# A change to a kernel

A Trainium2 kernel in raw Bass. Each change is traced through the code before it is run; then its result is given, and at the end why.

## The inputs

From the reference program:

~~~python
D_MODEL = 1024
BATCH = 1
SEQ = 512
DEPTH = 2
DEC_BATCH = 8
DEC_SEQ = 4
PAST_LEN = 2048
PAGE_SIZE = 128
N_AB_LAYERS = (DEPTH + 1) // 2
N_C_LAYERS = DEPTH // 2
A_HEADS = 8
A_HEAD_DIM = 64
A_WIDTH = A_HEADS * A_HEAD_DIM
Q_BLOCK = 128
B_WIDTH = D_MODEL // 2
B_CONV = 3
AB_IN_WIDTH = 3 * A_WIDTH + A_HEADS + 3 * B_WIDTH
AB_OUT_WIDTH = A_WIDTH + B_WIDTH
C_HEADS = 8
C_KEY_DIM = 128
C_VAL_DIM = 128
C_QK_WIDTH = C_HEADS * C_KEY_DIM
C_V_WIDTH = C_HEADS * C_VAL_DIM
C_CONV = 4
C_CONV_WIDTH = 2 * C_QK_WIDTH + C_V_WIDTH
C_IN_WIDTH = C_CONV_WIDTH + C_V_WIDTH + 2 * C_HEADS
C_CHUNK = 64
D_FF = 2816
NORM_EPS = 1e-6
DT_MIN = 1e-3
DT_MAX = 1e-1
kernel_name = 'fox_shortconv_gdn_macaron_decode_step'
~~~

The reference program's inputs, by name, type and shape:

~~~text
x_prompt: float32 [1, 512, 1024]
x_sample: float32 [8, 4, 1024]
cache_a_k: float32 [1, 160, 128, 8, 64]
cache_a_v: float32 [1, 160, 128, 8, 64]
cache_a_logf: float32 [1, 160, 128, 8]
page_table: int32 [8, 16]
state_b_conv: float32 [1, 8, 2, 512]
state_c_conv: float32 [1, 8, 3, 3072]
state_c_S: float32 [1, 8, 8, 128, 128]
norm_g: float32 [2, 6, 1024]
ffn_w_gate: float32 [2, 2, 1024, 2816]
ffn_w_up: float32 [2, 2, 1024, 2816]
ffn_w_down: float32 [2, 2, 2816, 1024]
ab_w_in: float32 [1, 1024, 3080]
ab_b_f: float32 [1, 8]
ab_conv_w: float32 [1, 3, 512]
ab_w_out: float32 [1, 1024, 1024]
c_w_in: float32 [1, 1024, 4112]
c_conv_w: float32 [1, 4, 3072]
c_a_log: float32 [1, 8]
c_dt_bias: float32 [1, 8]
c_norm_w: float32 [1, 128]
c_w_out: float32 [1, 1024, 1024]
~~~

## The kernel

This version passes the check below. Parts that the changes do not touch are left out, as marked.

~~~python
from contextlib import ExitStack
import numpy as np
import concourse.bass as bass
from concourse import mybir
from concourse.alu_op_type import AluOpType as ALU
F32 = mybir.dt.float32
F32R = mybir.dt.float32r
I32 = mybir.dt.int32
ACT = mybir.ActivationFunctionType
AX = mybir.AxisListType
P = 128
D_MODEL = 1024
KD = D_MODEL // P
SEQ = 512
DEC_B = 8
DEC_S = 4
NS = DEC_B * DEC_S
T = SEQ + NS
TH = T // 2
PT = SEQ // P
D_FF = 2816
KF = D_FF // P
DEPTH = 2
EPS = 1e-6
KU = KF // 2
RAW = 4
MAGIC = 0x5F3759DF
A_HEADS = 8
A_DIM = 64
A_WIDTH = A_HEADS * A_DIM
NP = A_HEADS // 2
PAGE = 128
PAGES = 2048 // PAGE
B_WIDTH = D_MODEL // 2
B_CONV = 3
MB = B_WIDTH // P
NEG = -1e30
TINY = 1e-15
KR = 8
GP = 4
C_HEADS = 8
C_CONV = 4
GH = 4
# ... lines 44 to 93 left out
PRIMED = 2
PRIMED_SEMS = ("hidden_ready", "o_decode_ready", "y_accumulated", "conv_ready", "conv_acc")
SUBLAYERS = [("ffn", 0, 0), ("ab", 0, 0), ("ffn", 0, 1), ("ffn", 1, 0), ("c", 1, 0), ("ffn", 1, 1)]
def build(nc, io, subs=SUBLAYERS):
    stack = ExitStack()
    with stack:
        sems = {}
        def sem(name):
            if name not in sems:
                sems[name] = stack.enter_context(nc.semaphore(name))
            return sems[name]
        top = [0]
        nth = {}
        for both, even, odd in STAGES.values():
# ... lines 108 to 110 left out
        def reached(name):
            engine = [x for x in STAGES if name in sum(STAGES[x], ())][0]
            passed.append(engine)
            assert passed.count(engine) == nth[name], name
            return 1
        def place(name, shape, dt, at=None):
            size = int(np.prod(shape[1:])) * 4
            off = top[0] if at is None else at
            if at is None:
                top[0] += (size + 31) // 32 * 32
            return nc.alloc_sbuf_tensor_at(name, shape, dt, offset=base + off), off
        base = nc.sbuf_base if not callable(nc.sbuf_base) else nc.sbuf_base()
        base = (base + 31) // 32 * 32
        xT, _ = place("xT", [P, KD, T], F32)
        hd_hi, at_hd = place("hd_hi", [P, KD, T], F32R)
        hd_lo, _ = place("hd_lo", [P, KD, T], F32R)
        h_hi, at_h = place("h_hi", [P, KF, T], F32R)
        h_lo, _ = place("h_lo", [P, KF, T], F32R)
        raw, at_w = place("w_raw", [P, RAW, KU * P], F32)
        w_hi, _ = place("w_hi", [P, 2, KU * P], F32R)
        w_lo, _ = place("w_lo", [P, 2, KU * P], F32R)
        scr, at_scr = place("scratch", [P, 4, T], F32)
        ident, _ = place("ident", [P, P], F32)
        ones, _ = place("ones", [P, P], F32)
        gains, _ = place("gains", [P, DEPTH * 6 * KD], F32)
        rb, at_rb_free = place("rstd_rows", [P, T], F32)
        small, _ = place("small", [P, 64], F32)
        primer, _ = place("primer", [1, len(PRIMED_SEMS)], F32)
        y_ffn, _ = place("y_ffn", [P, KD, T], F32, at=at_hd)
        y_mix, _ = place("y_mix", [P, KD, T], F32, at=at_h)
        causal, _ = place("causal", [P, P], F32)
        before, _ = place("pages_before", [P, P], F32)
        same_b, _ = place("same_sample", [P, DEC_B], F32)
        fold, _ = place("fold_quarters", [P, NS], F32)
        new_mask, _ = place("new_key_mask", [NS, NS], F32)
        k_rows_s, at_krs = place("k_rows_sample", [NS, A_WIDTH], F32)
        small2, _ = place("c_small_2", [P, 104], F32)
        proj, _ = place("ab_proj", [P, 24, T], F32, at=at_h)
        at_free = [at_h + 24 * T * 4]
        def ab(name, shape, dt=F32, at=None):
            t, off = place(name, shape, dt, at=at_free[0] if at is None else at)
            if at is None:
                at_free[0] += (int(np.prod(shape[1:])) * 4 + 31) // 32 * 32
            return t, off
        at_free[0] = at_h + 12 * T * 4 + PAGES * A_WIDTH * 4
        k_rows = [ab("k_rows", [P, PT, P], at=at_h + 24 * T * 4 + i * SEQ * 4)[0] for i in range(NP - 1)]
        at_over = at_free[0]
        aug_q, _ = ab("aug_q", [P, SEQ])
        aug_k, _ = ab("aug_k", [P, SEQ])
        v_rows, at_vr = ab("v_rows", [P, NP, PT, P])
        k_rows.append(ab("k_rows", [P, PT, P])[0])
        probs, at_probs = ab("probs", [P, 2, SEQ])
        probs_t, at_probs_t = ab("probs_turned", [P, 2, SEQ])
        logf_t, _ = ab("logf_by_head", [A_HEADS, T])
        cum, _ = ab("cum_by_head", [A_HEADS, T])
        ck_past, _ = ab("cum_past", [P, A_HEADS, P])
        v_rows_s, _ = ab("v_rows_sample", [NS, A_WIDTH])
        k_new, _ = ab("k_new", [P, NP, NS])
        q_dec, _ = ab("q_decode", [P, NP, NS])
        cq_rows, _ = ab("cum_query_rows", [P, A_HEADS, NS])
        o_dec, _ = ab("o_decode", [P, NP, NS])
        lf_rows, _ = ab("logf_rows", [P, PT + 1, A_HEADS])
        b_tail, _ = ab("b_tail", [P, MB, 2 + DEC_B * 2])
        assert at_free[0] <= at_h + 2 * KF * T * 4, at_free[0] - at_h - 2 * KF * T * 4
        seg, _ = ab("segment_ones", [A_HEADS, T], at=at_vr)
        b_rows, _ = ab("b_state_rows", [DEC_B * 2, B_WIDTH], at=at_vr + T * 4)
        bw_rows, _ = ab("b_weight_rows", [B_CONV * MB, P], at=at_vr + T * 4 + B_WIDTH * 4)
# ... lines 178 to 188 stand in the diff
                 for slot, (x, n) in enumerate((("biases_0", 256), ("biases_1", 256), ("new_biases", 256), ("q_now", 160)))]
        bias_dec = [t[:, :].rearrange("p (g n) -> p g n", n=NS) for t in spare[0:2]]
        bias_new, q_now = spare[2][0:NS, :], spare[3][:, :]
        q_diag = q_now.rearrange("p (q x) -> p q x", x=NS + 8)
        o_rows = scr[:, 3, 0:A_WIDTH]
        tiny_ab, _ = place("ab_small", [P, 8 * NS + 128], F32)
# ... lines 195 to 202 left out
        row_max = [tiny_ab[:, 120 + q:121 + q] for q in range(2)]
# ... lines 204 to 213 left out
        qkv, _ = place("c_qkv", [P, 24, T], F32, at=at_h)
        z_t, _ = place("c_z", [P, 8, T], F32, at=at_h + 24 * T * 4)
        at_free[0] = at_h + 32 * T * 4
        incl, _ = ab("incl", [P, P])
        later, _ = ab("later", [P, P])
        halves_m, _ = ab("half_masks", [P, LEVELS, P])
        incl_s, _ = ab("incl_sample", [P, P])
        same_s, _ = ab("same_sample_tokens", [P, P])
        own_blocks, _ = ab("own_blocks", [P, GH, DEC_B])
        own_b, _ = ab("own_sample", [P, DEC_B])
        own_head, _ = ab("own_head", [P, GH])
        c_w, _ = ab("c_conv_weights", [P, 96])
# ... lines 226 to 228 left out
        hist_rows, _ = ab("c_state_rows", [24, 3072], at=at_s0)
        cw_rows, _ = ab("c_weight_rows", [96, P], at=at_s0 + 12288)
        conv_acc, _ = ab("conv_acc", [P, 2, 3 + SEQ + 7 * DEC_B], at=at_s0)
        tail, _ = ab("c_tail", [P, 24, 27], at=at_s0 + 4608)
        hist, _ = ab("c_history", [P, 24 * 24], at=at_s0 + 12800)
        s_all1, _ = ab("states_1", [P, GH, DEC_B, P], at=at_h + 16 * T * 4)
        s_all = (s_all0, s_all1)
        s_turned, _ = ab("states_turned", [P, 8, GH, P], at=at_h)
        tail_rows = [ab(f"tail_rows_{x}", [27, 1024], at=at_s0 + at)[0] for x, at in enumerate((0, 7200, 11296))]
        ba_t, _ = ab("ba_by_feature", [P, T], at=at_stage_s)
# ... lines 239 to 264 left out
        square_s, _ = place("square_samples", [P, 16, NS], F32, at=hd_slots[15])
# ... lines 266 to 276 left out
        k_rows_sq, _ = place("k_square_rows", [P, SEQ], F32, at=scr_slots[0])
        q_rows_sq, _ = place("q_square_rows", [P, SEQ], F32, at=homes[0]["kd1"])
        vec, _ = place("norms", [P, 9, 36], F32)
# ... lines 280 to 282 left out
        c_small, _ = place("c_small", [P, 512], F32, at=at_krs)
# ... lines 284 to 299 left out
        rows_p, _ = place("rows_prompt", [P, PT, D_MODEL], F32, at=at_h)
        rows_s, _ = place("rows_sample", [NS, D_MODEL], F32, at=at_h + PT * D_MODEL * 4)
        gain_rows, _ = place("gain_rows", [DEPTH * 6 * KD, P], F32, at=at_h + (PT + 1) * D_MODEL * 4)
        at_row = at_h + (PT + 2) * D_MODEL * 4
        row_squares, _ = place("row_squares", [P, PT + 1, D_MODEL], F32, at=at_row)
        row_diag, _ = place("row_diag", [P, T], F32, at=at_row + 5 * D_MODEL * 4)
        row_small, _ = place("row_small", [P, 3, 8], F32, at=at_row + 6 * D_MODEL * 4)
        ps = stack.enter_context(nc.psum_tensor("ps", [P, 8, 512], F32))
# ... lines 308 to 311 left out
        def half(h):
# ... lines 313 to 317 left out
        gemms = {}
# ... lines 319 to 325 left out
        def rows(w):
# ... lines 327 to 333 left out
        def plain(w, at=0):
# ... lines 335 to 358 left out
        def nk_of(n):
            for name in order:
                g = gemms[name]
                if g["n0"] <= n < g["end"]:
                    return g["nk"]
            return 0
        def sp_unit(e, g, i, j):
            n = g["first"] + j
            slot = n % RAW
            if n >= RAW or not isinstance(i, int):
                e.wait_ge(sem("w_lo_ready"), i * 4 + (n - RAW + 1))
            opens = g["lead"] is not None and isinstance(i, int) and i == 0 and j == 0
            e.dma_start(raw[:, slot, 0:g["nk"] * P].rearrange("p (k n) -> p k n", n=P),
                        g["lead"] if opens else g["source"](i, j)).then_inc(sem(f"w_raw{slot}"), 16)
        def sp_gemm(e, g, only=None, after=0):
            start = after
            if g["lead"] is not None and not after:
                n = g["n0"]
                if n >= RAW:
                    e.wait_ge(sem("w_lo_ready"), n - RAW + 1)
                e.dma_start(raw[:, n % RAW, 0:KD * P].rearrange("p (k n) -> p k n", n=P),
                            g["source"](0, 0)).then_inc(sem(f"w_raw{n % RAW}"), 16)
            if only is not None:
                for i in only:
                    for j in range(4):
                        sp_unit(e, g, i, j)
                return
            if g["first"] < RAW and not after:
                for j in range(4):
                    sp_unit(e, g, 0, j)
                start = 1
            with e.Fori(start, g["quads"]) as i:
                for j in range(4):
                    sp_unit(e, g, i, j)
        def act_split(e, n, i, nk):
            if not nk:
                return
            e.wait_ge(sem(f"w_raw{n % RAW}"), i * 16 + 16 * (n // RAW + 1))
            if n >= 2:
                e.wait_ge(sem("unit_done"), i * 4 + (n - 1))
            e.copy(w_hi[:, n % 2, 0:nk * P], raw[:, n % RAW, 0:nk * P]).then_inc(sem("w_hi_ready"), 1)
        def dve_split(e, n, i, nk):
            if not nk:
                return
            e.wait_ge(sem("w_hi_ready"), i * 4 + (n + 1))
            e.tensor_tensor(w_lo[:, n % 2, 0:nk * P], raw[:, n % RAW, 0:nk * P],
                            w_hi[:, n % 2, 0:nk * P].bitcast(F32), ALU.subtract).then_inc(sem("w_lo_ready"), 1)
# ... lines 406 to 411 left out
        def pe_unit(e, n, i, nk, x_hi, x_lo, k0, bank, first, last, after=None, ahead=None):
            e.wait_ge(sem("w_lo_ready"), i * 4 + (n + 1))
# ... lines 414 to 438 left out
                    e.wait_ge(sem("w_lo_ready"), n + 1)
# ... lines 440 to 466 left out
            e.wait_ge(sem("vector_stage"), nth["row_diag_ready"])
# ... lines 468 to 567 left out
                        e.wait_ge(sem("vector_stage"), nth["hist_out"])
# ... lines 569 to 658 left out
                        e.wait_ge(sem("w_lo_ready"), n + 1)
# ... lines 660 to 677 left out
        def act_y(e, g, y, s, pre):
# ... lines 679 to 682 left out
            def whole(i, j):
                n = g["first"] + j
                act_split(e, n + 2, i, g["nk"])
                if per == 4 or j % 2:
# ... lines 687 to 689 left out
                    if isinstance(i, int) and i == 0 and t == 0:
                        to = scr[:, 2, :]
                    else:
                        to = scr[:, t % 2, :]
# ... lines 694 to 810 left out
                            ).then_inc(sem("vector_stage"), reached("row_diag_ready"))
# ... lines 812 to 906 left out
            e.wait_ge(sem(name), count[key])
# ... lines 908 to 918 stand in the diff
            return g // 8, g % 2, (g % 8) // 2
# ... lines 920 to 929 stand in the diff
        flat_b = scr[:, :, :].rearrange("p a t -> p (a t)")
        ext_b, acc_b = flat_b[:, 0:W + 2], flat_b[:, 2 * T:2 * T + W + 2]
        def pool_ab(e):
# ... lines 933 to 954 left out
            if gemms["ab_qkv"]["n0"]:
                e.wait_ge(sem("unit_done"), gemms["ab_qkv"]["n0"])
# ... lines 957 to 979 left out
                                ).then_inc(sem("biases"), 1)
            e.wait_ge(sem("vector_stage"), nth["gates_out"])
            to = bias_new.rearrange("p (b h t) -> p b h t", h=A_HEADS, t=DEC_S)
# ... lines 983 to 986 left out
                            ALU.add).then_inc(sem("biases"), 1)
# ... lines 988 to 1000 left out
                              ).then_inc(sem("conv_b_ext"), 1)
# ... lines 1002 to 1014 left out
            e.wait_ge(sem("vector_stage"), nth["conv_b_done"])
            e.wait_ge(sem("kv_stored"), 2 * 16 * NP)
# ... lines 1017 to 1030 left out
        def sp_ab(e):
# ... lines 1032 to 1035 left out
            if gemms["ab_qkv"]["n0"]:
                e.wait_ge(sem("unit_done"), gemms["ab_qkv"]["n0"])
# ... lines 1038 to 1045 left out
            e.wait_ge(sem("vector_stage"), nth["logf_rows_ready"])
# ... lines 1047 to 1052 left out
            for name, first, t in (("a_v_prompt", 0, [v_rows[:, i] for i in range(NP)]), ("a_k_prompt", NP, k_rows)):
                dst = io[name].rearrange("l b (c p) h d -> p (l b c) (h d)", p=P)
                for i in range(NP):
                    e.wait_ge(sem(f"rows_out{i % 2}"), (first + i) // 2 + 1)
                    e.dma_start(dst[:, :, i * P:(i + 1) * P], t[i][:, :, :]).then_inc(sem("kv_stored"), 16)
            for x, (name, t) in enumerate((("a_k_sample", k_rows_s), ("a_v_sample", v_rows_s))):
                e.wait_ge(sem(f"rows_out{x}"), NP + 1)
# ... lines 1060 to 1077 stand in the diff
                for g in range(KR, PAGES):
                    load_key_page(b, g)
# ... lines 1080 to 1083 left out
            e.wait_ge(sem("scalar_stage"), nth["b_tail_out"])
            e.dma_start(io["b_conv_prompt"].rearrange("l b j d -> (l b j) d"), b_out_rows[0:2, :]).then_inc(sem("stored"), 16)
            e.dma_start(io["b_conv_sample"].rearrange("l b j d -> (l b j) d"), b_out_rows[2:2 + 2 * DEC_B, :]
                        ).then_inc(sem("stored"), 16)
# ... lines 1088 to 1093 stand in the diff
            pe_head(e, at, ((g["n0"], 0), (g["n0"] + 1, 6)))
            def gate_pieces(u):
# ... lines 1096 to 1103 left out
                    e.wait_ge(sem("vector_stage"), nth["page_totals"])
# ... lines 1105 to 1108 left out
                    e.wait_ge(sem("vector_stage"), nth["pages_cumulated"])
# ... lines 1110 to 1112 left out
                    e.wait_ge(sem("vector_stage"), nth["cumulated"])
# ... lines 1114 to 1120 left out
            def row_set(x):
# ... lines 1122 to 1125 left out
                if x >= NP:
                    e.wait_ge(sem(f"rows_out{x % 2}"), (x - NP) // 2 + 1)
# ... lines 1128 to 1131 left out
                else:
                    for i in range(NP):
                        tile = (NP if x == 2 * NP else 2 * NP) + i
                        mm = e.transpose(ps[0:NS, 4 + x % 2, i * P:(i + 1) * P], proj[:, tile, SEQ:T], ident[:, :])
# ... lines 1136 to 1148 stand in the diff
                         ).then_inc(sem("scores_ready"), 1)
            def turn(t):
                i, a, c = step(t)
# ... lines 1152 to 1166 stand in the diff
                if t < STEPS:
                    scores(t)
                if 0 <= t - 2 < STEPS:
                    turn(t - 2)
                if t >= 3:
                    pv(t - 3)
# ... lines 1173 to 1190 left out
                pe_unit(e, g["first"] + 12 + v, 0, KD, hd_hi, hd_lo, 0, ab_bank(12 + v), True, True, among)
            def page_turn(b, g):
# ... lines 1193 to 1221 stand in the diff
                                  start=True, stop=True)
                mm.then_inc(sem("new_scored"), 1)
# ... lines 1224 to 1229 left out
            def value_pages(b, pages):
# ... lines 1231 to 1233 left out
                for g in pages:
# ... lines 1235 to 1237 left out
                    e.matmul(ps[j * NS:(j + 1) * NS, 5, :], p_dec[:, g, :], v_page[:, g, :], start=g < 4,
                             stop=j > 0 and g >= PAGES - 4).then_inc(sem("v_page_used"), 1)
            def new_values(b, last=False):
                e.matmul(ps[0:NS, 5, :], p_new, v_rows_s[:, :], start=False, stop=True)
                e.wait_ge(sem("sums_ready"), b + 1)
                e.wait_ge(sem("new_out"), DEC_B if last else b + 2)
# ... lines 1244 to 1246 left out
            def turn_output(b):
                e.wait_ge(sem("o_rows_ready"), b + 1)
                for q in range(NP):
                    mm = e.matmul(ps[:, 3, 256 + q * NS:256 + (q + 1) * NS], o_rows[:, q * P:(q + 1) * P], fold[:, :],
                                  start=True, stop=True)
# ... lines 1252 to 1304 stand in the diff
                group_turn(b, 3)
            def out_opening(ks):
                for k in ks:
                    for h in range(2):
                        pe_passes(e, g_out["first"], k, hd_hi, hd_lo, k, 0, h, k == MB, False)
            g_out = gemms["ab_out"]
            e.wait_ge(sem("w_lo_ready"), g_out["first"] + 1)
            e.wait_ge(sem("vector_stage"), nth["conv_b_done"])
# ... lines 1313 to 1322 left out
        def act_ab(e, at):
# ... lines 1324 to 1337 left out
            def row_set(x):
                i = x % NP
                e.wait_ge(sem("kv_rows_psum"), x + 1)
                if x == 2 * NP:
                    e.copy(k_rows_s[:, :], ps[0:NS, 4, :]).then_inc(sem("rows_out0"), 1)
                else:
                    to = v_rows[:, i] if x < NP else k_rows[i][:, :, :]
                    e.copy(to.rearrange("p c n -> p (c n)"), ps[:, 4 + i, :]).then_inc(sem("rows_out0"), 1)
            def exp(t):
                i, a, c = step(t)
# ... lines 1348 to 1364 stand in the diff
                    act_split(e, n, 0, nk_of(n))
# ... lines 1366 to 1368 left out
                if slot in step_in:
                    t = step_in[slot]
                    if 0 <= t - 2 < STEPS:
# ... lines 1372 to 1380 stand in the diff
                    since(e, "group_scored", b * 4 + (g // GP - 1))
                turned_out(e.copy, b, g)
# ... lines 1383 to 1389 stand in the diff
                e.activation(p_new, s_new, ACT.Exp)
                e.activation(p_dec[:, :, :], s_dec[:, :, :], ACT.Exp).then_inc(sem("p_decode"), 1)
            def conv_high(m):
                e.wait_ge(sem("conv_b_mixed"), m + 1)
# ... lines 1394 to 1436 stand in the diff
            act_y(e, gemms["ab_out"], y_mix, at, True)
        def dve_ab(e, at):
            g = gemms["ab_qkv"]
            def evict(u):
                e.wait_ge(sem("unit_done"), g["first"] + u + 1)
                tile = u if u < 12 else 12 + b_tile(u - 12)
                to = halves(proj[:, tile, :])
# ... lines 1444 to 1449 left out
            def gate_pieces(u):
# ... lines 1451 to 1488 left out
                if u == 10:
# ... lines 1490 to 1497 left out
                    e.tensor_copy(b_w, ps[:, 4, 64:64 + B_CONV * MB]).then_inc(sem("vector_stage"), reached("b_state_out"))
# ... lines 1499 to 1508 left out
            def row_set(x):
# ... lines 1510 to 1513 left out
                else:
                    to = v_rows[:, i] if x < NP else k_rows[i][:, :, :]
                    e.tensor_copy(to.rearrange("p c n -> p (c n)"), ps[:, 4 + i, :]).then_inc(sem("rows_out1"), 1)
            def aug(i):
                if i:
                    e.wait_ge(sem("scores_ready"), 8 * i)
                for a in range(2):
                    head = ident[0:A_HEADS, 2 * i + a:2 * i + a + 1]
                    e.tensor_scalar(aug_k[64 * a:64 * a + A_HEADS, :], cum[:, 0:SEQ], head, -1.0, ALU.mult, ALU.mult)
                    ins = e.tensor_scalar(aug_q[64 * a + 32:64 * a + 32 + A_HEADS, :], cum[:, 0:SEQ], head, None, ALU.mult)
                ins.then_inc(sem("aug_ready"), 1)
# ... lines 1525 to 1533 stand in the diff
                e.wait_ge(sem("probs_ready"), t + 1)
                chain(e, e.reciprocal(row_inv[t % 2], row_sum[t % 2]))
                n = (c + 1) * P
                e.tensor_scalar(probs[:, t % 2, 0:n], probs[:, t % 2, 0:n], row_inv[t % 2], None,
                                ALU.mult).then_inc(sem("probs_normed"), 1)
            def taps(m):
                e.wait_ge(sem("conv_b_ext"), m + 1)
# ... lines 1541 to 1546 left out
            for slot in range(96):
# ... lines 1548 to 1561 left out
                if slot in step_in:
                    t = step_in[slot]
                    if 0 <= t - 1 < STEPS:
# ... lines 1565 to 1572 stand in the diff
                since(e, "new_scored", b)
                since(e, "group_scored", b * 4)
# ... lines 1575 to 1579 left out
                e.tensor_copy(small[:, 30:31], q_now[:, 0:1]).then_inc(sem("q_now_ready"), 1)
            def page_out(b, g):
                e.wait_ge(sem("k_page_turned"), b * PAGES + (g + 1))
                turned_out(e.tensor_copy, b, g)
            by_pair = lambda t: t.rearrange("p g (q x) -> p g q x", q=NP)
            def group_out(b, G):
                e.wait_ge(sem("group_turned"), b * 4 + (G + 1))
                e.wait_ge(sem("biases"), b * 2 + (G // 2 + 2))
# ... lines 1588 to 1594 stand in the diff
                e.tensor_reduce(group_mx[:, G, :], s_dec[:, G * GP:(G + 1) * GP, :].rearrange("p g n -> p n g"), AX.X, ALU.max
                                ).then_inc(sem("decode_step"), 1)
            def new_out(b):
# ... lines 1598 to 1600 left out
                e.tensor_tensor(s_new, ps[0:NS, 3, 0:NS], bias_new[:, bass.ds(b * NS, NS)], ALU.add).then_inc(sem("new_out"), 1)
            def maxima(b):
                e.wait_ge(sem("decode_step"), b * 7 + 4)
                e.tensor_reduce(mx_dec, group_mx.rearrange("p x n -> p n x"), AX.X, ALU.max).then_inc(sem("decode_step"), 1)
                e.wait_ge(sem("decode_step"), b * 7 + 5)
                e.wait_ge(sem("new_out"), b + 1)
                e.tensor_tensor(mx_dec[0:NS], mx_dec[0:NS], s_new, ALU.max).then_inc(sem("max_ready"), 1)
            def maxima_diag(b):
                e.wait_ge(sem("max_turned"), b + 1)
                e.tensor_reduce(m_dec, ps[0:NS, 4, 0:P], AX.X, ALU.max).then_inc(sem("decode_step"), 1)
# ... lines 1611 to 1618 left out
            def sums(b):
                e.wait_ge(sem("p_decode"), b + 1)
                since(e, "pv_decode", b)
                e.tensor_reduce(sm_dec, p_dec[:, :, :].rearrange("p g n -> p n g"), AX.X, ALU.add).then_inc(sem("decode_step"), 1)
                e.wait_ge(sem("decode_step"), b * 7 + 7)
                e.tensor_tensor(sm_dec[0:NS], sm_dec[0:NS], p_new, ALU.add).then_inc(sem("sums_ready"), 1)
            def output_rows(b):
                e.wait_ge(sem("pv_decode"), b + 1)
                since(e, "o_turned", b)
                e.reciprocal(inv_dec[:, 0:1], ps[:, 3, 200:201]).then_inc(sem("inv_ready"), 1)
                e.wait_ge(sem("inv_ready"), b + 1)
                e.tensor_scalar(o_rows[:, :], ps[:, 5, :], inv_dec[:, 0:1], None, ALU.mult).then_inc(sem("o_rows_ready"), 1)
            def output(b):
# ... lines 1632 to 1637 left out
                ins.then_inc(sem("o_decode_ready"), 1)
            def conv_low(m):
                e.wait_ge(sem("mixed_ab_hi"), m + 1)
                return e.tensor_tensor(hd_lo[:, MB + m, :], proj[:, 12 + m, :], hd_hi[:, MB + m, :].bitcast(F32), ALU.subtract)
# ... lines 1642 to 1693 stand in the diff
            e.tensor_tensor(hd_lo[:, 0:NP, SEQ:T], o_dec[:, :, :], hd_hi[:, 0:NP, SEQ:T].bitcast(F32), ALU.subtract
                            ).then_inc(sem("vector_stage"), reached("mixed_ready"))
            dve_y(e, gemms["ab_out"], at)
# ... lines 1697 to 1802 left out
        def pool_delta(e):
# ... lines 1804 to 1823 left out
            def samples_masked(gp, y):
# ... lines 1825 to 1831 left out
                to = kq_m[gp][y]
# ... lines 1833 to 1920 left out
        def pe_delta(e, squares_summed, sums_turned, sample_sums, gates_cumulated):
# ... lines 1922 to 1986 left out
            def output_turned(c, gp):
# ... lines 1988 to 1994 left out
                for j in range(heads(c)):
                    to = ps[:, 4 * gp + 3, j * P:(j + 1) * P] if c < PT else ps[:, 3, gp * P:(gp + 1) * P]
# ... lines 1997 to 2170 left out
        def pe_c(e, at):
# ... lines 2172 to 2201 left out
            def sample_sums():
                e.wait_ge(sem("sq_ready"), 5)
                e.wait_ge(sem("vector_stage"), nth["c_gate_abs"])
                for y in range(4):
                    to, first = P + 32 + y, (y + 2) % 4 * GH
# ... lines 2207 to 2294 left out
        def act_delta(e, squared):
# ... lines 2296 to 2304 left out
            def values(c):
                for gp in range(2):
# ... lines 2307 to 2309 left out
                    to = tile("v", c, gp) if c else tile("b", c, gp)
# ... lines 2311 to 2356 left out
            def prompt_high(k):
                e.copy(hd_hi[:, k, 0:SEQ], z_t[:, k, 0:SEQ]).then_inc(sem("mixed_high"), 1)
# ... lines 2359 to 2423 left out
        def dve_c(e, at):
# ... lines 2425 to 2433 left out
            def conv(e, i, j):
                m = i * 4 + j
                step = [0]
# ... lines 2437 to 2517 left out
        def dve_delta(e, sums_in):
# ... lines 2519 to 2599 left out
            def corrected(c, l):
                for gp in range(2):
# ... lines 2602 to 2604 left out
                    step = in_bank(1 if c == PT else 0, c, gp, P // 2).rearrange("p h (b x) -> p h b x", x=2 ** l)
# ... lines 2606 to 2623 left out
            def prompt_low(k):
                e.wait_ge(sem("mixed_high"), k + 1)
                if k >= 6:
                    e.wait_ge(sem("q_by_states"), 2 * DEC_B)
                e.tensor_tensor(hd_lo[:, k, 0:SEQ], z_t[:, k, 0:SEQ], hd_hi[:, k, 0:SEQ].bitcast(F32),
                                ALU.subtract).then_inc(sem("mixed_parts"), 1)
# ... lines 2630 to 2883 left out
~~~

## The check

Each version is built for the chip and then run in the instruction-level simulator with its race detector on. The run must end, and the outputs must be finite and agree with the reference within bounds. A version can fail by a data race, a semaphore race, a deadlock, NaN or inf, wrong values, a read of memory that it has not written, or a refusal by the build. The simulator fills memory that was never written with NaN and refuses most reads of bytes that still belong to an earlier tile. The race detector takes semaphore waits and drains, with what follows from them, as order. Queue order serves between TensorE's matmuls and transposes, except in the row-tile case below; on another engine it does not order a compute instruction's write after an earlier compute instruction's read, whatever the distance. It also counts as data races, when nothing orders them, two engines on one PSUM bank and 32-partition quadrant, reads included; two matmuls from different row tiles of one tiling mode into one bank and quadrant; and two Pool instructions in which different Q7 cores both read or both write the same 16 partitions, the cores being counted from each operand's start partition. A wait on an engine's compute instruction covers its earlier compute instructions. Most reads of SBUF or PSUM bytes last written under another tensor's name are refused, padding included.

## Change 1, to the kernel above

~~~diff
--- before.py
+++ after.py
@@ -178,11 +178,9 @@
         pages_f, _ = ab("logf_pages", [P, PAGE, A_HEADS], at=at_probs)
         pages_c, _ = ab("cum_pages", [P, A_HEADS, PAGE], at=at_probs_t)
         b_out_rows = scr[0:2 + DEC_B * 2, 0, 0:B_WIDTH]
-        k_page, _ = ab("k_pages", [P, KR, A_WIDTH], at=at_h + 12 * T * 4 - KR * A_WIDTH * 4)
+        k_page_kept, _ = ab("k_pages", [P, KR // 2, A_WIDTH], at=at_h + 12 * T * 4 - KR // 2 * A_WIDTH * 4)
         v_page, _ = ab("v_pages", [P, PAGES, A_WIDTH], at=at_h + 12 * T * 4)
-        k_turned, _ = ab("k_turned", [P, 2, NP, GP * PAGE], at=at_over)
-        s_rows, _ = ab("s_rows", [P, 2, GP * PAGE], at=at_over + 16384)
-        s_dec, _ = ab("s_decode", [P, PAGES, NS], at=at_over + 20480)
+        k_turned = [ab("k_turned", [P, NP, GP * PAGE], at=at_hd + x * KD * T * 4)[0] for x in range(2)]
         p_dec, _ = ab("p_decode", [P, PAGES, NS], at=at_over + 22528)
         pt_row, _ = place("page_row", [1, DEC_B * PAGES], I32)
         spare = [place(f"decode_{x}", [P, n], F32, at=at_w + (slot * KU + KD) * P * 4)[0]
@@ -908,11 +906,20 @@
         def since(e, name, count):
             if not isinstance(count, int) or count > 0:
                 e.wait_ge(sem(name), count)
+        out_first = gemms["ab_out"]["first"]
+        k_page_raw = [place("k_pages_raw", [P, KR // 4, A_WIDTH], F32, at=at_w + (out_first + 2 + x) % RAW * KU * P * 4)[0]
+                      for x in range(2)]
+        w_free = at_w + (RAW + (out_first + 1) % 2) * KU * P * 4
+        s_rows, _ = place("s_rows", [P, 2, GP * PAGE], F32, at=w_free)
+        s_dec, _ = place("s_decode", [P, PAGES, NS], F32, at=w_free + 2 * KU * P * 4)
+        def key_page(g):
+            x = g % KR
+            return k_page_kept[:, x, :] if x < KR // 2 else k_page_raw[(x - KR // 2) // 2][:, x % 2, :]
         ROWS_AT = ((2, 0), (2, 1), (3, 2), (3, 3), (5, 4), (5, 5), (6, 6), (6, 7), (8, 8), (8, 9))
         STEPS = 2 * NP * PT
-        slot_of = lambda t: 10 + 5 * t // 2
-        step_in = {slot_of(t): t for t in range(STEPS + 3)}
-        assert max(step_in) < 96
+        step_in = {64: 0, 74: 1, 84: 2}
+        later_step = lambda b, x: 3 + 4 * b + x
+        assert later_step(DEC_B - 1, 3) == STEPS + 2
         def rows_in(slot):
             return [x for at, x in ROWS_AT if at == slot]
         def step(g):
@@ -920,10 +927,9 @@
         def ab_bank(u):
             return 2 * u if u < 4 else 2 * (u % 2)
         GROUPS = PAGES // GP
-        turn_bank = lambda G: 7 if G % 2 == 0 else 4
         def turned_out(op, b, g):
             x, G = g % 2, g // GP
-            to = k_turned[:, G % 2, :, (g % GP) * PAGE:(g % GP + 1) * PAGE]
+            to = k_turned[G % 2][:, :, (g % GP) * PAGE:(g % GP + 1) * PAGE]
             op(to, ps[:, x, :].rearrange("p (q n) -> p q n", n=PAGE)).then_inc(sem(f"k_turned{x}"), 1)
         EP, ES = 2 + SEQ, DEC_S + 2
         W = EP + DEC_B * ES - 2
@@ -1060,18 +1066,19 @@
                 e.dma_start(io[name].rearrange("l b t h d -> (l b t) (h d)"), t[:, :]).then_inc(sem("stored"), 16)
             for j in range(1, 4):
                 sp_unit(e, gemms["ab_gates"], 2, j)
-            sp_gemm(e, gemms["ab_out"], only=[0])
+            sp_unit(e, gemms["ab_out"], 0, 0)
+            sp_unit(e, gemms["ab_out"], 0, 1)
             k_cache = io["cache_a_k"].rearrange("l n s h d -> s (l n) (h d)")
             last_page = k_cache.shape[1] - 1
             def load_key_page(b, g):
                 page = e.value_load(pt_row[0:1, bass.ds(b * PAGES + g, 1)], min_val=0, max_val=last_page)
                 since(e, "k_page_turned", b * PAGES + (g - KR + 1))
-                e.dma_start(k_page[:, KR - 1 - g % KR, :].rearrange("p (o n) -> p o n", o=1),
+                e.dma_start(key_page(g).rearrange("p (o n) -> p o n", o=1),
                             k_cache[:, bass.ds(page, 1), :]).then_inc(sem(f"k_page{g % KR // 2}"), 16)
             e.wait_ge(sem("kv_rows_psum"), 2 * NP + 2)
             for g in range(KR // 2):
                 load_key_page(0, g)
-            e.wait_ge(sem("scores_ready"), STEPS)
+            e.wait_ge(sem("w_lo_ready"), out_first)
             for g in range(KR // 2, KR):
                 load_key_page(0, g)
             def load_pages(b, another):
@@ -1088,6 +1095,9 @@
             with e.Fori(1, DEC_B - 1) as b:
                 load_pages(b, True)
             load_pages(DEC_B - 1, False)
+            e.wait_ge(sem("k_page_turned"), DEC_B * PAGES)
+            sp_unit(e, gemms["ab_out"], 0, 2)
+            sp_unit(e, gemms["ab_out"], 0, 3)
             sp_gemm(e, gemms["ab_out"], only=[1])
         def pe_ab(e, at):
             g = gemms["ab_qkv"]
@@ -1136,13 +1146,14 @@
                 mm.then_inc(sem("kv_rows_psum"), 1)
             def scores(t):
                 i, a, c = step(t)
-                if t < 2:
-                    e.wait_ge(sem(f"rows_out{t}"), NP + 1)
+                if t == 0:
+                    for x in range(2):
+                        e.wait_ge(sem(f"rows_out{x}"), NP + 1)
                 if t % 8 == 0:
                     e.wait_ge(sem("aug_ready"), i + 1)
-                since(e, "probs_ready", t - 1)
+                since(e, "probs_ready", t)
                 n = (c + 1) * P
-                out = ps[:, 4 + t % 2, 0:n]
+                out = ps[:, 6, 0:n]
                 rows64 = slice(64 * a, 64 * a + 64)
                 e.matmul(out, proj[rows64, i, c * P:(c + 1) * P], proj[rows64, NP + i, 0:n], start=True, stop=False)
                 e.matmul(out, aug_q[rows64, c * P:(c + 1) * P], aug_k[rows64, 0:n], start=False, stop=True
@@ -1152,15 +1163,15 @@
                 e.wait_ge(sem("probs_normed"), t + 1)
                 since(e, "probs_turned", t)
                 for k in range(c + 1):
-                    mm = e.transpose(ps[:, 6, k * P:(k + 1) * P], probs[:, t % 2, k * P:(k + 1) * P], ident[:, :])
+                    mm = e.transpose(ps[:, 7, k * P:(k + 1) * P], probs[:, t % 2, k * P:(k + 1) * P], ident[:, :])
                 mm.then_inc(sem("probs_turned_psum"), 1)
             def pv(t):
                 i, a, c = step(t)
                 e.wait_ge(sem("probs_turned"), t + 1)
-                if t % 8 == 0:
-                    since(e, "o_taken", i)
+                if a == 0:
+                    since(e, "o_taken", t // 2)
                 for k in range(c + 1):
-                    mm = e.matmul(ps[64 * a:64 * a + 64, 7, c * P:(c + 1) * P], v_rows[:, i, k, 64 * a:64 * a + 64],
+                    mm = e.matmul(ps[64 * a:64 * a + 64, 3, 3 * P:4 * P], v_rows[:, i, k, 64 * a:64 * a + 64],
                                   probs_t[:, t % 2, k * P:(k + 1) * P], start=k == 0, stop=k == c)
                 mm.then_inc(sem("pv_done"), 1)
             def attention(t):
@@ -1193,29 +1204,30 @@
                 e.wait_ge(sem(f"k_page{g % KR // 2}"), b * 64 + 32 * (g // KR + 1))
                 since(e, f"k_turned{g % 2}", b * 8 + g // 2)
                 for q in range(NP):
-                    mm = e.transpose(ps[:, g % 2, q * P:(q + 1) * P], k_page[:, KR - 1 - g % KR, q * P:(q + 1) * P], ident[:, :])
+                    mm = e.transpose(ps[:, g % 2, q * P:(q + 1) * P], key_page(g)[:, q * P:(q + 1) * P], ident[:, :])
                 mm.then_inc(sem("k_page_turned"), 1)
             def group_scores(b, G):
                 for x in range(2):
                     e.wait_ge(sem(f"k_turned{x}"), b * 8 + (G * 2 + 2))
                 if G == 0:
                     e.wait_ge(sem("q_now_ready"), b + 1)
-                since(e, "s_rows_ready", b * 4 + (G - 1))
+                since(e, "s_rows_ready", b * 4 + G)
                 for q in range(NP):
-                    mm = e.matmul(ps[q * NS:(q + 1) * NS, 2 + 4 * (G % 2), :], q_now[:, q * 40:q * 40 + NS],
-                                  k_turned[:, G % 2, q, :], start=True, stop=True)
+                    mm = e.matmul(ps[q * NS:(q + 1) * NS, 2, :], q_now[:, q * 40:q * 40 + NS],
+                                  k_turned[G % 2][:, q, :], start=True, stop=True)
                 mm.then_inc(sem("group_scored"), 1)
             def group_turn(b, G):
                 e.wait_ge(sem("s_rows_ready"), b * 4 + (G + 1))
-                since(e, "group_out", b * 4 + (G - 1))
-                if G == 1:
+                since(e, "group_out", b * 4 + G)
+                if G == 0:
                     since(e, "shifted", b)
                 for x in range(GP):
-                    mm = e.transpose(ps[:, turn_bank(G), x * P:(x + 1) * P], s_rows[:, G % 2, x * PAGE:(x + 1) * PAGE],
+                    mm = e.transpose(ps[:, 4, x * P:(x + 1) * P], s_rows[:, G % 2, x * PAGE:(x + 1) * PAGE],
                                      ident[:, :])
                 mm.then_inc(sem("group_turned"), 1)
             def new_scores(b):
-                e.wait_ge(sem("o_decode_ready"), PRIMED + b - 1) if not isinstance(b, int) else None
+                if b:
+                    e.wait_ge(sem("o_decode_ready"), PRIMED + b - 1)
                 e.wait_ge(sem("q_now_ready"), b + 1)
                 for q in range(NP):
                     mm = e.matmul(ps[0:NS, 3, q * 8:q * 8 + 8], k_new[:, q, :], q_now[:, q * 40:q * 40 + 8],
@@ -1252,53 +1264,67 @@
                 mm.then_inc(sem("o_turned"), 1)
             e.wait_ge(sem("gpsimd_stage"), nth["ab_zeros"])
             e.wait_ge(sem("proj_ready"), 23)
-            for g in range(4):
-                page_turn(0, g)
+            page_turn(0, 0)
+            page_turn(0, 1)
             e.wait_ge(sem("proj_ready"), 24)
+            attention(later_step(0, 0))
+            page_turn(0, 2)
+            page_turn(0, 3)
             group_scores(0, 0)
+            attention(later_step(0, 1))
+            e.wait_ge(sem("conv_b_ext"), MB)
+            for m in range(MB):
+                mm = e.transpose(ps[0:2 + 2 * DEC_B, 5, m * P:(m + 1) * P], b_tail[:, m, :], ident[:, :])
+            mm.then_inc(sem("tensor_stage"), reached("b_tail_psum"))
+            attention(later_step(0, 2))
             for g in range(4, 8):
                 page_turn(0, g)
             group_scores(0, 1)
             new_scores(0)
-            e.wait_ge(sem("o_taken"), NP)
             group_turn(0, 0)
             for g in range(8, 12):
                 page_turn(0, g)
+            attention(later_step(0, 3))
             group_scores(0, 2)
             group_turn(0, 1)
             for g in range(12, 16):
                 page_turn(0, g)
             group_scores(0, 3)
             group_turn(0, 2)
-            e.wait_ge(sem("conv_b_ext"), MB)
-            for m in range(MB):
-                mm = e.transpose(ps[0:2 + 2 * DEC_B, 5, m * P:(m + 1) * P], b_tail[:, m, :], ident[:, :])
-            mm.then_inc(sem("tensor_stage"), reached("b_tail_psum"))
             group_turn(0, 3)
             e.wait_ge(sem("scalar_stage"), nth["b_tail_out"])
-            with e.Fori(1, DEC_B) as b:
-                for g in range(3):
-                    page_turn(b, g)
+            for b in range(1, DEC_B):
+                page_turn(b, 0)
+                page_turn(b, 1)
+                attention(later_step(b, 0))
+                page_turn(b, 2)
                 maxima_turned(b - 1)
                 page_turn(b, 3)
                 maxima_spread(b - 1)
                 page_turn(b, 4)
                 group_scores(b, 0)
-                for g in range(5, 8):
-                    page_turn(b, g)
+                page_turn(b, 5)
+                attention(later_step(b, 1))
+                page_turn(b, 6)
+                page_turn(b, 7)
                 new_scores(b)
                 page_turn(b, 8)
                 group_scores(b, 1)
                 group_turn(b, 0)
                 value_pages(b - 1, range(8))
-                for g in range(9, 13):
-                    page_turn(b, g)
+                page_turn(b, 9)
+                page_turn(b, 10)
+                attention(later_step(b, 2))
+                page_turn(b, 11)
+                page_turn(b, 12)
                 group_scores(b, 2)
                 group_turn(b, 1)
                 value_pages(b - 1, range(8, PAGES))
                 new_values(b - 1)
-                for g in range(13, 16):
-                    page_turn(b, g)
+                page_turn(b, 13)
+                attention(later_step(b, 3))
+                page_turn(b, 14)
+                page_turn(b, 15)
                 group_turn(b, 2)
                 group_scores(b, 3)
                 turn_output(b - 1)
@@ -1348,17 +1374,27 @@
                 since(e, "probs_turned_psum", t - 1)
                 e.wait_ge(sem("row_max"), t + 1)
                 n = (c + 1) * P
-                e.activation(probs[:, t % 2, 0:n], ps[:, 4 + t % 2, 0:n], ACT.Exp, bias=row_max[t % 2],
+                e.activation(probs[:, t % 2, 0:n], ps[:, 6, 0:n], ACT.Exp, bias=row_max[t % 2],
                              accum_out=row_sum[t % 2]).then_inc(sem("probs_ready"), 1)
             def turned(t):
                 i, a, c = step(t)
                 e.wait_ge(sem("probs_turned_psum"), t + 1)
                 since(e, "pv_done", t - 1)
                 n = (c + 1) * P
-                e.copy(probs_t[:, t % 2, 0:n], ps[:, 6, 0:n]).then_inc(sem("probs_turned"), 1)
-            def o_out(i):
-                e.wait_ge(sem("pv_done"), 8 * i + 8)
-                e.copy(proj[:, i, 0:SEQ], ps[:, 7, :]).then_inc(sem("o_taken"), 1)
+                e.copy(probs_t[:, t % 2, 0:n], ps[:, 7, 0:n]).then_inc(sem("probs_turned"), 1)
+            def o_out(t):
+                i, a, c = step(t)
+                e.wait_ge(sem("pv_done"), t + 1)
+                e.copy(proj[:, i, c * P:(c + 1) * P], ps[:, 3, 3 * P:4 * P]).then_inc(sem("o_taken"), 1)
+            def turned_in(b, x):
+                if later_step(b, x) - 2 < STEPS:
+                    turned(later_step(b, x) - 2)
+            def exp_in(b, x):
+                if later_step(b, x) < STEPS:
+                    exp(later_step(b, x))
+            def o_out_in(b, x):
+                if later_step(b, x) % 2 == 0:
+                    o_out(later_step(b, x) - 3)
             for slot in range(96):
                 if slot % 8 == 0:
                     n = g["first"] + 12 + slot // 8 + 1
@@ -1372,9 +1408,6 @@
                         turned(t - 2)
                     if t < STEPS:
                         exp(t)
-                    if t >= 10 and t % 8 == 2:
-                        o_out(t // 8 - 1)
-            e.wait_ge(sem("kv_stored"), 2 * 16 * NP)
             def page_out(b, g):
                 e.wait_ge(sem("k_page_turned"), b * PAGES + (g + 1))
                 if g % GP < 2:
@@ -1383,7 +1416,7 @@
             def rows_out(b, G):
                 e.wait_ge(sem("group_scored"), b * 4 + (G + 1))
                 since(e, "group_turned", b * 4 + (G - 1))
-                e.copy(s_rows[:, G % 2, :], ps[:, 2 + 4 * (G % 2), :]).then_inc(sem("s_rows_ready"), 1)
+                e.copy(s_rows[:, G % 2, :], ps[:, 2, :]).then_inc(sem("s_rows_ready"), 1)
             def exp_scores(b):
                 e.wait_ge(sem("shifted"), b + 1)
                 since(e, "pv_decode", b)
@@ -1394,43 +1427,65 @@
                 e.copy(hd_hi[:, MB + m, :], proj[:, 12 + m, :]).then_inc(sem("mixed_ab_hi"), 1)
             def prompt_high(i):
                 e.copy(hd_hi[:, i, 0:SEQ], proj[:, i, 0:SEQ]).then_inc(sem("mixed_ab_hi"), 1)
-            for g in range(4):
-                page_out(0, g)
+            page_out(0, 0)
+            page_out(0, 1)
+            turned_in(0, 0)
+            page_out(0, 2)
+            page_out(0, 3)
+            exp_in(0, 0)
             for m in range(MB - 1):
                 conv_high(m)
+            rows_out(0, 0)
+            turned_in(0, 1)
+            exp_in(0, 1)
+            o_out_in(0, 1)
+            conv_high(MB - 1)
+            e.wait_ge(sem("tensor_stage"), nth["b_tail_psum"])
+            e.copy(b_out_rows[:, :], ps[0:2 + 2 * DEC_B, 5, :]).then_inc(sem("scalar_stage"), reached("b_tail_out"))
+            turned_in(0, 2)
+            exp_in(0, 2)
             page_out(0, 4)
-            rows_out(0, 0)
             page_out(0, 6)
-            conv_high(MB - 1)
-            n = gemms["ab_qkv"]["first"] + 25
-            act_split(e, n, 0, nk_of(n))
             rows_out(0, 1)
             page_out(0, 8)
             page_out(0, 10)
-            for i in range(2):
-                prompt_high(i)
+            turned_in(0, 3)
+            exp_in(0, 3)
+            o_out_in(0, 3)
             rows_out(0, 2)
             page_out(0, 12)
             page_out(0, 14)
-            for i in range(2, NP):
-                prompt_high(i)
             rows_out(0, 3)
-            e.wait_ge(sem("tensor_stage"), nth["b_tail_psum"])
-            e.copy(b_out_rows[:, :], ps[0:2 + 2 * DEC_B, 5, :]).then_inc(sem("scalar_stage"), reached("b_tail_out"))
-            with e.Fori(1, DEC_B) as b:
-                for g in range(5):
-                    page_out(b, g)
+            for b in range(1, DEC_B):
+                page_out(b, 0)
+                page_out(b, 1)
+                turned_in(b, 0)
+                page_out(b, 2)
+                page_out(b, 3)
+                exp_in(b, 0)
+                page_out(b, 4)
                 exp_scores(b - 1)
                 rows_out(b, 0)
+                turned_in(b, 1)
                 page_out(b, 6)
+                exp_in(b, 1)
                 page_out(b, 8)
+                o_out_in(b, 1)
                 rows_out(b, 1)
                 page_out(b, 10)
+                turned_in(b, 2)
                 page_out(b, 12)
+                exp_in(b, 2)
                 rows_out(b, 2)
+                turned_in(b, 3)
                 page_out(b, 14)
+                exp_in(b, 3)
                 rows_out(b, 3)
+                o_out_in(b, 3)
+            for i in range(NP):
+                prompt_high(i)
             exp_scores(DEC_B - 1)
+            act_split(e, out_first + 1, 0, nk_of(out_first + 1))
             e.wait_ge(sem("o_decode_ready"), PRIMED + DEC_B)
             e.copy(hd_hi[:, 0:NP, SEQ:T], o_dec[:, :, :]).then_inc(sem("sample_hi"), 1)
             e.wait_ge(sem("stored"), 16 * 6)
@@ -1525,9 +1580,9 @@
             def row_maxima(t):
                 i, a, c = step(t)
                 e.wait_ge(sem("scores_ready"), t + 1)
-                diagonal = ps[:, 4 + t % 2, c * P:(c + 1) * P]
+                diagonal = ps[:, 6, c * P:(c + 1) * P]
                 chain(e, e.tensor_tensor(diagonal, diagonal, causal[:, :], ALU.add))
-                e.tensor_reduce(row_max[t % 2], ps[:, 4 + t % 2, 0:(c + 1) * P], AX.X, ALU.max,
+                e.tensor_reduce(row_max[t % 2], ps[:, 6, 0:(c + 1) * P], AX.X, ALU.max,
                                 negate=True).then_inc(sem("row_max"), 1)
             def normalise(t):
                 i, a, c = step(t)
@@ -1565,8 +1620,6 @@
                         normalise(t - 1)
                     if t < STEPS:
                         row_maxima(t)
-                        if t % 8 == 7 and t < STEPS - 1:
-                            aug(t // 8 + 1)
             evict(23)
             chain(e, e.memset(q_now[:, :], 0.0))
             def queries(b):
@@ -1588,7 +1641,7 @@
                 if G == 0:
                     since(e, "p_decode", b)
                 at = slice(G * GP, (G + 1) * GP)
-                rows = ps[:, turn_bank(G), :].rearrange("p (g q r) -> p g q r", g=GP, q=NP)[:, :, :, 0:2 * DEC_S]
+                rows = ps[:, 4, :].rearrange("p (g q r) -> p g q r", g=GP, q=NP)[:, :, :, 0:2 * DEC_S]
                 bias = bias_dec[G // 2][:, G % 2 * GP:(G % 2 + 1) * GP, :]
                 e.tensor_tensor(by_pair(s_dec[:, at, :]), rows, by_pair(bias), ALU.subtract).then_inc(sem("group_out"), 1)
                 e.wait_ge(sem("group_out"), b * 4 + (G + 1))
@@ -1642,52 +1695,76 @@
             def prompt_low(i):
                 e.wait_ge(sem("mixed_ab_hi"), MB + i + 1)
                 e.tensor_tensor(hd_lo[:, i, 0:SEQ], proj[:, i, 0:SEQ], hd_hi[:, i, 0:SEQ].bitcast(F32), ALU.subtract)
+            def maxima_in(b, x):
+                t = later_step(b, x)
+                if t < STEPS:
+                    row_maxima(t)
+                    if t % 8 == 7 and t < STEPS - 1:
+                        aug(t // 8 + 1)
+            def normalise_in(b, x):
+                if later_step(b, x) < STEPS:
+                    normalise(later_step(b, x))
             queries(0)
+            normalise(later_step(0, 0) - 1)
+            maxima_in(0, 0)
             taps(3)
+            normalise_in(0, 0)
+            for m in range(MB - 1):
+                conv_low(m)
+            maxima_in(0, 1)
+            conv_low(MB - 1).then_inc(sem("vector_stage"), reached("conv_b_done"))
+            normalise_in(0, 1)
+            maxima_in(0, 2)
             page_out(0, 5)
-            conv_low(0)
             page_out(0, 7)
-            for m in range(1, MB):
-                ins = conv_low(m)
-            ins.then_inc(sem("vector_stage"), reached("conv_b_done"))
+            normalise_in(0, 2)
             new_out(0)
             group_out(0, 0)
             page_out(0, 9)
             page_out(0, 11)
-            for i in range(2):
-                prompt_low(i)
+            maxima_in(0, 3)
             group_out(0, 1)
-            n = g["first"] + 25
-            dve_split(e, n, 0, nk_of(n))
+            normalise_in(0, 3)
             page_out(0, 13)
             page_out(0, 15)
-            for i in range(2, NP):
-                prompt_low(i)
             group_out(0, 2)
-            with e.Fori(1, DEC_B) as b:
+            for b in range(1, DEC_B):
                 group_out(b - 1, 3)
                 maxima(b - 1)
+                maxima_in(b, 0)
                 queries(b)
                 maxima_diag(b - 1)
                 shift(b - 1)
+                normalise_in(b, 0)
                 page_out(b, 5)
+                maxima_in(b, 1)
                 page_out(b, 7)
                 sums(b - 1)
                 new_out(b)
+                normalise_in(b, 1)
                 group_out(b, 0)
                 page_out(b, 9)
                 page_out(b, 11)
+                maxima_in(b, 2)
                 group_out(b, 1)
+                normalise_in(b, 2)
                 output_rows(b - 1)
                 page_out(b, 13)
+                maxima_in(b, 3)
                 page_out(b, 15)
                 group_out(b, 2)
+                normalise_in(b, 3)
                 output(b - 1)
             group_out(DEC_B - 1, 3)
             maxima(DEC_B - 1)
+            for i in range(2):
+                prompt_low(i)
             maxima_diag(DEC_B - 1)
             shift(DEC_B - 1)
+            for i in range(2, NP):
+                prompt_low(i)
             sums(DEC_B - 1)
+            dve_split(e, out_first + 1, 0, nk_of(out_first + 1))
             output_rows(DEC_B - 1)
             output(DEC_B - 1)
             e.wait_ge(sem("sample_hi"), 1)
~~~

### Trace

1. The hunks, in order.
 - Buffers: `k_page` is split into `k_page_kept` (4 pages) and `k_page_raw` (2 x 2 pages in raw weight slots). `k_turned` becomes two tiles over hd_hi and hd_lo. `s_rows` and `s_dec` move to one w_hi and one w_lo slot.
 - Helpers: `step_in` holds only t = 0, 1, 2. `later_step(b, x)` = 3+4b+x. `turn_bank` is gone.
 - SP: loads ab_out units 0 and 1, waits `w_lo_ready`, and loads units 2 and 3 after all the key pages.
 - PE attention: scores in bank 6, turned probs in bank 7, pv in bank 3 columns 384:512.
 - PE decode: group scores in bank 2, group turns in bank 4.
 - PE order: unrolled loop with `attention(...)` interleaved.
 - ACT: `o_out` per pair of steps; the `kv_stored` wait is removed; `turned_in`, `exp_in`, `o_out_in` are interleaved; the split of unit out_first+1 moves to the end.
 - DVE: `maxima_in` and `normalise_in` are interleaved; prompt_low and the split move to the end.

2. Kept pages. at_h+26112-8192 = at_h+17920, up to 26112. A proj tile is 2176 B, so this lies in tiles 8..11, whose transposes end before `kv_rows_psum` 10. SP waits for 10. Closed.

3. Raw pages. Each takes 4096 B of a 5632 B slot, and the `spare` tiles start at 4096. The slots are those of units out_first+2 and +3, last read by units out_first-2 and -1. `e.wait_ge(sem("w_lo_ready"), out_first)` covers those reads, and the new loads wait for `k_page_turned` 128. Could that first wait hang? Slot 88 splits unit first+24 = out_first from a load issued earlier, so no.

4. `s_rows` (4096 B) and `s_dec` (2048 B) lie over the slots of parity out_first+1, last read by PE unit out_first-1. The first `rows_out(0, 0)` waits `group_scored` 1, a PE instruction after that unit. At the end `act_split` follows `exp_scores(7)`, which waits `shifted` 8 and so follows every group turn. `dve_split` follows `sums(7)`, which waits `p_decode` 8. Closed.

5. `k_turned`: each tile is 4·512·4 = 8192 B, within tiles 0..3 (8704 B) of hd_hi or hd_lo. The conv parts use tiles 4..7. The first write follows `page_turn(0, 0)`, after all projection passes. `prompt_high` follows `rows_out(7, 3)`. Nothing is now written over v_rows or k_rows[3] by ACT, so the removed `kv_stored` wait protected the old placement. Closed.

6. Attention banks. `scores(0)` waits rows_out0 and rows_out1 at 5, so banks 6 and 7 are evicted. `scores(t)` waits `probs_ready` t, freeing bank 6. `turn(t)` waits `probs_turned` t, freeing bank 7. The first pv is in attention(3), after `proj_ready` 24, so the projection has left bank 3.

7. Progress through b = 0. attention(3) needs exp(2), normalise(1), turned(0), all in slot 84. attention(4) needs exp(3), row_maxima(3), normalise(2), turned(1); each precedes any wait on a later PE item. attention(5) needs exp(4), normalise(3) and `o_taken` 1 from o_out(1). attention(6) needs exp(5) and turned(3). At b = 1, row_maxima(7) waits `scores_ready` 8, aug(1) follows it, and scores(8) waits `aug_ready` 2. No cycle appears.

8. Bank 4: `group_turn(b, 0)` waits `group_out` 4b and `shifted` b, so the maxima reads are over. Closed. Bank 2: `group_scores` waits `s_rows_ready` 4b+G, so it is free.

9. Bank 3 now has three engines on it.
 - PE writes: new_scores (columns 0:32, rows 0:32), the sum read at column 200, turn_output (256:384), pv (384:512).
 - DVE reads: new_out, output_rows (`ps[:, 3, 200:201]`) and output.
 - ACT reads: o_out (`ps[:, 3, 3 * P:4 * P]`).
 The Trainium skill's PSUM page states that different columns of one bank and quadrant still collide between two engines. So each pair needs a semaphore order.

10. Question: is `turn_output(0)` ordered with ACT's `o_out(7)`? At b = 1, x = 3, later_step = 10, so `o_out_in(1, 3)` runs o_out(7). On ACT it stands after `rows_out(1, 3)`, which waits `group_scored` 8, given by `group_scores(1, 3)`. On PE the very next call is `turn_output(b - 1)`, whose printed wait is `e.wait_ge(sem("o_rows_ready"), b + 1)`, that is 1, a DVE increment. DVE's output_rows(0) waits nothing from o_out(7); its program position follows only group_out(1, 1) and normalise(9). The `o_taken` 4 that o_out(7) gives is first awaited by pv(8), in attention(11) at b = 2. So PE writes bank 3, all 128 partitions, with ACT's read of bank 3 unordered against it. Both become ready right after group_scores(1, 3). This does not close.

11. Question: is `output_rows(0)` ordered with pv(7)? PE runs new_values(0), page_turn(1, 13), attention(10). page_turn(1, 13) needs k_turned1 at 14, page_out(1, 11). scores(10) needs `probs_ready` 10, hence row_maxima(9). turn(8) needs normalise(8). pv(7) needs turned(7), and being a = 1 has no `o_taken` wait. All the DVE work named stands before output_rows(0). So pv(7), rows 64:128 of bank 3, has no order with DVE's read of column 200 over all partitions. A second fault, met earlier in program order.

12. new_out against pv: at b = 0, page_turn(0, 11) waits k_turned1 at 5, page_out(0, 9), which follows new_out(0) on DVE; then attention(6) is safe. At b = 1, page_turn(1, 9) needs only page_out(1, 7), before new_out(1). Part of value_pages, which stands between, is left out, so this pair is left undecided.

13. Of the other o_out calls, o_out(1) and o_out(5) are followed on PE by pv(2) and pv(6), each with a = 0, which wait `o_taken` 1 and 3. new_scores(1) precedes page_turn(1, 8), which ACT's page_out(1, 8) awaits before o_out(5). Closed.

14. Weighing: space, placement and liveness close for the new tiles. The shared bank 3 does not. pv(7) against output_rows(0), and o_out(7) against turn_output(0), are both without order in the first decode iteration of the unrolled loop, whatever the timing. Wrong values could follow only afterwards. The forecast is a PSUM bank race.

Verdict before the run: it fails with a data race (chance of passing: 6 in 100).

### Result

The version failed with a data race.

~~~text
PsumBankConflict: PSUM bank conflict (core 0): DVE READ(ps) and the earlier Activation READ(ps) both use PSUM bank 3, partitions 0-31, and nothing orders them: the earlier instruction is Activation instruction #261 and engine DVE is only synchronized with Activation instructions through #255.
Prior Instruction I-16007 : ACT TensorCopy wait:S[pv_done]>=6 out=[dt.float32@ab_proj_73_set+256:[[13056, 128], [1, 128]]] in=[dt.float32@ps_set+1920:[[4096, 128], [1, 128]]]  update:S[o_taken]++1
Current Instruction I-18998 : DVE TensorTensor wait:S[biases]>=1 out=[dt.float32@ab_small_108_set+224:[[384, 32], [1, 32]]] in=[dt.float32@ps_set+1536:[[4096, 32], [1, 32]], dt.float32@decode_new_biases_106_set+32:[[256, 32], [1, 32]]] op=AluOpType.add  update:S[new_out]++1
~~~

## Trying a fix

Steps 9 to 11 found the fault: `pv` and `o_out` share bank 3 with decode. The message names step 12's neighbour: `o_out(5)` (wait `pv_done` 6, column 384) against `new_out(1)` (column 0), on partitions 0-31. Bank 7 is touched only by PE and ACT, so moving `pv` there cures every pair.

~~~diff
--- before.py
+++ after.py
@@ -1163,4 +1163,5 @@
                 e.wait_ge(sem("probs_normed"), t + 1)
                 since(e, "probs_turned", t)
+                since(e, "o_taken", t)
                 for k in range(c + 1):
                     mm = e.transpose(ps[:, 7, k * P:(k + 1) * P], probs[:, t % 2, k * P:(k + 1) * P], ident[:, :])
@@ -1169,8 +1170,6 @@
                 i, a, c = step(t)
                 e.wait_ge(sem("probs_turned"), t + 1)
-                if a == 0:
-                    since(e, "o_taken", t // 2)
                 for k in range(c + 1):
-                    mm = e.matmul(ps[64 * a:64 * a + 64, 3, 3 * P:4 * P], v_rows[:, i, k, 64 * a:64 * a + 64],
+                    mm = e.matmul(ps[64 * a:64 * a + 64, 7, 3 * P:4 * P], v_rows[:, i, k, 64 * a:64 * a + 64],
                                   probs_t[:, t % 2, k * P:(k + 1) * P], start=k == 0, stop=k == c)
                 mm.then_inc(sem("pv_done"), 1)
@@ -1178,8 +1177,8 @@
                 if t < STEPS:
                     scores(t)
+                if t >= 3:
+                    pv(t - 3)
                 if 0 <= t - 2 < STEPS:
                     turn(t - 2)
-                if t >= 3:
-                    pv(t - 3)
             for u in range(1, 12):
                 if u == 2:
@@ -1386,6 +1385,8 @@
                 i, a, c = step(t)
                 e.wait_ge(sem("pv_done"), t + 1)
-                e.copy(proj[:, i, c * P:(c + 1) * P], ps[:, 3, 3 * P:4 * P]).then_inc(sem("o_taken"), 1)
+                rows64 = slice(64 * a, 64 * a + 64)
+                e.copy(proj[rows64, i, c * P:(c + 1) * P], ps[rows64, 7, 3 * P:4 * P]).then_inc(sem("o_taken"), 1)
             def turned_in(b, x):
+                o_out(later_step(b, x) - 3)
                 if later_step(b, x) - 2 < STEPS:
                     turned(later_step(b, x) - 2)
@@ -1393,7 +1394,4 @@
                 if later_step(b, x) < STEPS:
                     exp(later_step(b, x))
-            def o_out_in(b, x):
-                if later_step(b, x) % 2 == 0:
-                    o_out(later_step(b, x) - 3)
             for slot in range(96):
                 if slot % 8 == 0:
@@ -1439,5 +1437,4 @@
             turned_in(0, 1)
             exp_in(0, 1)
-            o_out_in(0, 1)
             conv_high(MB - 1)
             e.wait_ge(sem("tensor_stage"), nth["b_tail_psum"])
@@ -1452,5 +1449,4 @@
             turned_in(0, 3)
             exp_in(0, 3)
-            o_out_in(0, 3)
             rows_out(0, 2)
             page_out(0, 12)
@@ -1471,5 +1467,4 @@
                 exp_in(b, 1)
                 page_out(b, 8)
-                o_out_in(b, 1)
                 rows_out(b, 1)
                 page_out(b, 10)
@@ -1482,5 +1477,5 @@
                 exp_in(b, 3)
                 rows_out(b, 3)
-                o_out_in(b, 3)
+            e.wait_ge(sem("o_taken"), STEPS)
             for i in range(NP):
                 prompt_high(i)
~~~

Bank 7 becomes a strict chain: `turned(t)` reads, `pv(t)` writes, `o_out(t)` reads its 64 rows, `turn(t + 1)` waits `o_taken` t+1. Counts end at 32. On ACT `o_out` stands right before the `turned` that already waited for the same `attention`, so no new cycle appears. The added wait orders `prompt_high` after `o_out(31)`. Bank 3 returns to its decode order. The main risk is a second fault later in the unrolled loop or in left-out lines. Chance of passing: 77 in 100.

The patched version passed the check.

The run confirms that with `pv` in bank 7 the shared bank is cured; no chip run was made. "only by PE and ACT" is false: DVE's `row_set` reads `ps[:, 4 + i, :]`, before `scores(0)`. `o_out(31)` has no `turned` behind it. Given up: `turn(t)` ahead of `pv(t - 1)`, and one `o_out` per two steps. By the printed lines the wait before `prompt_high` adds no order: `rows_out(7, 3)` waits for `group_scores(7, 3)`, which waits for ACT's `page_out(7, 14)`, and that now stands after `o_out(31)`.

## Why change 1 failed

The deciding rule is the check's, and the Trainium skill's PSUM page agrees: two engines on one bank and quadrant collide, reads and disjoint columns included. Before the change `pv` used bank 7, and PE's `e.wait_ge(sem("o_taken"), NP)` held decoding's use of it back until the last `o_out`, so bank 3 had no such reader. By the page's measurements a chip would be harmed too when the reads overlap: error 1004 and wrong data.

The trace in hindsight. The forecast was right, but it rested on other pairs than the one reported. Step 9 named the shared bank and its DVE and ACT reads, yet no step tested `new_out` against `o_out`.

Step 13 is false: "before o_out(5). Closed." It ordered only PE's `new_scores(1)` before `o_out(5)`, not DVE's read of the result.

Steps 10 and 11 hold on the printed waits, though no run reported them. The patched version has neither pair, since `pv` and `o_out` have left bank 3. Step 12's doubt about `new_out(1)` rested on left-out lines; it falls away with the move and stays unsettled for the failing version.

To carry over. When a change moves an accumulator into a PSUM bank that other engines already use, list every access to that bank and test each pair on different engines that shares a 32-partition quadrant, read against read too. Ordering the matmul before a read does not order the other engine's read of that matmul's result.
